# A change to a kernel

A Trainium2 kernel in raw Bass. Each change is traced through the code before it is run; then its result is given, and at the end why.

## The inputs

From the reference program:

~~~python
D_MODEL = 2048
BATCH = 1
SEQ = 256
DEPTH = 1
N_HEADS = 16
QK_NOPE_DIM = 128
QK_ROPE_DIM = 64
V_HEAD_DIM = 128
Q_LORA_RANK = 768
KV_LORA_RANK = 512
CONV_CHANNELS = D_MODEL
CONV_WIDTH = 31
CONV_PAD = CONV_WIDTH // 2
D_FF = 5632
ROPE_THETA = 10000.0
NORM_EPS = 1e-6
Q_BLOCK = 128
POS_OFFSET_MAX = 1024
COLS_CONV = 2 * CONV_CHANNELS
COLS_QDOWN = Q_LORA_RANK
COLS_KVDOWN = KV_LORA_RANK
COLS_KROPE = QK_ROPE_DIM
COLS_GATE_CONV = D_MODEL
COLS_GATE_MLA = D_MODEL
IN_COLS = COLS_CONV + COLS_QDOWN + COLS_KVDOWN + COLS_KROPE + COLS_GATE_CONV + COLS_GATE_MLA
IN_SPLITS = list(np.cumsum([COLS_CONV, COLS_QDOWN, COLS_KVDOWN, COLS_KROPE, COLS_GATE_CONV]).tolist())
kernel_name = "hybrid_conformer_mla_gated_encoder"
~~~

The reference program's inputs, by name, type and shape:

~~~text
x: float32 [1, 256, 2048]
positions: int32 [1, 256]
ffn1_norm_g: float32 [1, 2048]
ffn1_w_gate: float32 [1, 2048, 5632]
ffn1_w_up: float32 [1, 2048, 5632]
ffn1_w_down: float32 [1, 5632, 2048]
mix_norm_g: float32 [1, 2048]
w_in: float32 [1, 2048, 9536]
conv_w_dw: float32 [1, 31, 2048]
conv_b_dw: float32 [1, 2048]
conv_ln_g: float32 [1, 2048]
conv_ln_b: float32 [1, 2048]
conv_w_pw_out: float32 [1, 2048, 2048]
mla_q_norm_g: float32 [1, 768]
mla_w_uq: float32 [1, 768, 3072]
mla_kv_norm_g: float32 [1, 512]
mla_w_ukv: float32 [1, 512, 4096]
mla_w_o: float32 [1, 2048, 2048]
w_out: float32 [1, 2048, 2048]
ffn2_norm_g: float32 [1, 2048]
ffn2_w_gate: float32 [1, 2048, 5632]
ffn2_w_up: float32 [1, 2048, 5632]
ffn2_w_down: float32 [1, 5632, 2048]
final_norm_g: float32 [2048]
~~~

## The kernel

This version passes the check below. Parts that the changes do not touch are left out, as marked.

~~~python
from contextlib import ExitStack
import numpy as np
import concourse.bass as bass
from concourse import mybir
F32 = mybir.dt.float32
F32R = mybir.dt.float32r
I32 = mybir.dt.int32
ALU = mybir.AluOpType
ACT = mybir.ActivationFunctionType
AX = mybir.AxisListType
P = 128
T = 256
D = 2048
KT = D // P
D_FF = 5632
FT = D_FF // P
N_HEADS = 16
PAIRS = N_HEADS // 2
ROPE = 64
KV_RANK = 512
Q_RANK = 768
KVT = KV_RANK // P
QT = Q_RANK // P
TAPS = 31
# ... lines 25 to 28 left out
WIDE = 512
# ... lines 30 to 36 left out
class Group:
    def __init__(self, kind, stage, i, width, deep, u0):
        self.kind, self.stage, self.i, self.width, self.deep, self.u0 = kind, stage, i, width, deep, u0
        self.n = deep // DEEP
        self.last = u0 + self.n - 1
        self.pair = 0
        self.act_before = 0
        self.dve_before = 0
        self.turn = 0
        self.turns = 0
class Turn:
    def __init__(self, hi_before, lo_before, hi, lo):
# ... lines 49 to 55 stand in the diff
    def __init__(self):
        self.groups, self.turns, self.units = [], [], []
        self.u = self.acts = self.dves = self.his = self.los = 0
        for i in range(11):
            self.add("gate", "ffn1_up", i, WIDE, KT)
            self.add("up", "ffn1_up", i, WIDE, KT)
        for i in range(4):
            self.add("resid" , "ffn1_down", i, WIDE, FT)
        for i in range(4):
            self.add("glu_gate", "conv_in", i, WIDE, KT)
            self.add("glu", "conv_in", i, WIDE, KT)
        self.add("kv", "latents", 0, WIDE, KT)
# ... lines 68 to 74 stand in the diff
            self.add("sig_mla", "mla_gate", i, WIDE, KT)
        for i in range(2):
            self.add("qrope", "q_rope", i, WIDE, QT)
        self.heads = self.u
        for g in range(PAIRS):
# ... lines 80 to 86 stand in the diff
            self.add("mla", "mla_out", i, WIDE, KT)
        self.fore_turn = self.more_turns(8, 1, 0)
        self.back_turn = self.more_turns(8, 2, 0)
        for i in range(4):
            self.add("merge", "conv_out", i, WIDE, KT)
        for i in range(4):
            self.add("resid", "w_out", i, WIDE, KT)
        for i in range(11):
            self.add("gate", "ffn2_up", i, WIDE, KT)
            self.add("up", "ffn2_up", i, WIDE, KT)
        for i in range(4):
            self.add("final", "ffn2_down", i, WIDE, FT)
        self.ends = {g.last: n for n, g in enumerate(self.groups)}
        self.starts = {g.u0: n for n, g in enumerate(self.groups)}
        self.turn_at = {g.last + TURN_AFTER.get(g.kind, 2): n for n, g in enumerate(self.groups) if g.turns}
        pair = 0
        for n, g in enumerate(self.groups):
            if n == self.first_mla:
                pair = 0
            g.pair = pair
            pair = (pair + 1) % 3
    def add(self, kind, stage, i, width, deep):
        g = Group(kind, stage, i, width, deep, self.u)
        g.act_before, g.dve_before = self.acts, self.dves
        if kind in ON_ACT:
# ... lines 112 to 114 left out
        if kind in TURNS:
            n, hi, lo = TURNS[kind]
# ... lines 117 to 122 left out
    def more_turns(self, n, hi, lo):
        first = len(self.turns)
        for _ in range(n):
            self.turns.append(Turn(self.his, self.los, hi, lo))
            self.his += hi
            self.los += lo
        return first
# ... lines 130 to 133 left out
def encoder(nc, streams, xt_in, x_in, pos_in, gains_in, final_in, taps_in, const_in, freq_in, out):
    plan = Plan()
    groups, turns, units = plan.groups, plan.turns, plan.units
    n_units = len(units)
    H0 = plan.heads
    M0 = plan.at("mla_out")
    with ExitStack() as ctx:
        def sb(name, shape, dt=F32, stack=ctx):
            return stack.enter_context(nc.sbuf_tensor(name, shape, dt))
        def sem(name):
            return ctx.enter_context(nc.semaphore(name))
        raw = sb("raw", [P, SLOTS, UNIT])
# ... lines 146 to 152 stand in the diff
        pos_i = sb("pos_i", [P, 2], I32)
        pos_f = sb("pos_f", [P, 2])
        freq = sb("freq", [P, 2, ROPE])
        trig = sb("trig", [P, 2, 2, ROPE])
        sums = sb("sums", [P, 8, 2, 4])
# ... lines 158 to 163 left out
        rstd_q = sb("rstd_q", [P, 2])
        rstd_ln = sb("rstd_ln", [P, 2])
        neg_mean = sb("neg_mean", [P, 2])
        row_max = sb("row_max", [P, 2, 2])
        row_sum = sb("row_sum", [P, 2, 2])
# ... lines 169 to 175 stand in the diff
        laps = sb("laps", [P, 2, 2, ROPE], F32, outs)
        outs.close()
        prod = sb("prod", [P, 2, WIDE])
        opened = sb("opened", [P, 2, WIDE])
        conv_squares = opened[:, :, :].rearrange("p a b -> p (a b)")
        active = prod[:, :, :].rearrange("p a (b t) -> p (a b) t", b=2)
        sb("before_hidden", [P, 240])
        outs = ExitStack()
        hidden = sb("hidden", [P, FT, 2, T], F32R, outs)
        final_gain = sb("final_gain", [P, D], F32, outs)
        outs.close()
        outs = ExitStack()
        x0_squares = sb("x0_squares", [P, 2, D], F32, outs)
        sb("before_xt", [P, FT * 2 * T - KT * T - 2 * D], F32, outs)
        xt = sb("xt", [P, KT, T], F32, outs)
        outs.close()
        padded = sb("padded", [P, KT, T + 2 * PAD])
        conv = padded[:, :, PAD:PAD + T]
        sb("before_attn", [P, 32])
        outs = ExitStack()
# ... lines 196 to 205 stand in the diff
        cq_raw = sb("cq_raw", [P, 2, Q_RANK], F32, outs)
        kr = sb("kr", [P, 2, ROPE], F32, outs)
        kr_cos = sb("kr_cos", [P, 2, ROPE], F32, outs)
        kr_sin = sb("kr_sin", [P, 2, ROPE], F32, outs)
        k_rot = sb("k_rot", [P, 2, 2, ROPE], F32, outs)
        outs.close()
        sig_mla = sb("sig_mla", [P, 2, D])
        outs = ExitStack()
        conv_tok = sb("conv_tok", [P, 2, D], F32, outs)
# ... lines 215 to 224 stand in the diff
            gain[name] = gains[:, at:at + n, :]
            at += n
        bank = [ctx.enter_context(nc.psum_tensor(f"bank{n}", [P, WIDE], F32)) for n in range(6)]
        turned_bank = [ctx.enter_context(nc.psum_tensor(f"turned{n}", [P, WIDE], F32)) for n in range(2)]
        q_bank, k_bank, v_bank, out_bank = bank[0], bank[1], bank[2], bank[3]
# ... lines 230 to 234 left out
        xt_loaded = [sem(f"xt_loaded{j}") for j in range(KT // DEEP)]
# ... lines 236 to 241 left out
        unit_used = sem("unit_used")
# ... lines 243 to 245 left out
        turn_hi = sem("turn_hi")
        turn_lo = sem("turn_lo")
# ... lines 248 to 259 left out
        angle_step = sem("angle_step")
        angle_ready = sem("angle_ready")
        trig_ready = sem("trig_ready")
        cleared = sem("cleared")
        tap_made = sem("tap_made")
# ... lines 265 to 270 stand in the diff
        scores_ready = sem("scores_ready")
        max_step = sem("max_step")
        max_ready = sem("max_ready")
        exp_ready = sem("exp_ready")
        inv_ready = sem("inv_ready")
# ... lines 276 to 296 left out
        def turn_freed(n):
            t = turns[n]
            return (turn_lo, t.lo_before + t.lo) if t.lo else (turn_hi, t.hi_before + t.hi)
# ... lines 300 to 303 left out
        NEXT_GAIN = {"ffn1_down": "mix", "w_out": "ffn2"}
        FACTOR = {"ffn1_down": 0.5, "w_out": 1.0, "ffn2_down": 0.5}
        KV_END, Q_END = plan.stage("latents")[0].last, plan.stage("latents")[2].last
        MIX_END = plan.stage("ffn1_down")[-1].last
        FFN2_END = plan.stage("w_out")[-1].last
        D1 = plan.at("ffn1_down")
        TAIL = n_units - SLOTS
        HALF = D // 2
        BY_DVE = 1216
        X0_AT, OPEN_AT = 12, 16
        FORE, BACK = M0 + 6, M0 + 21
# ... lines 315 to 321 stand in the diff
            return t % 3 != 1
        def taps_made(n):
            return 4 * sum(by_scalar(m % TAPS) for m in range(n + 1))
        def taps_done(n):
# ... lines 326 to 329 left out
        def _(sp):
# ... lines 331 to 335 left out
            def load_xt(u):
                k = slice(DEEP * u, DEEP * (u + 1))
# ... lines 338 to 350 left out
            for u in range(KT // DEEP, n_units):
                if u == plan.at("ffn2_up") + 8:
                    sp.wait_ge(unit_used, plan.at("ffn2_up"))
                    sp.dma_start(final_gain[:, :], final_in).then_inc(final_loaded, 16)
                load(u)
                if X0_AT - 4 <= u < X0_AT:
                    cols = slice(WIDE * (u - X0_AT + 4), WIDE * (u - X0_AT + 5))
                    sp.dma_start(x[:, :, cols], x_in[:, :, cols]).then_inc(x_loaded, 16)
# ... lines 359 to 362 left out
            for n in range(2):
                cols = slice(BY_DVE // 2 * n, BY_DVE // 2 * (n + 1))
                sp.wait_ge(out_by_dve, n + 2)
                sp.dma_start(out[:, 1, cols], x[:, 1, cols]).then_inc(stored, 16)
            sp.wait_ge(stored, 80)
        @block.scalar
        def _(act):
            def round_unit(u):
# ... lines 371 to 373 left out
                if u >= SLOTS:
                    act.wait_ge(unit_used, u + 1 - SLOTS)
                act.activation(w_hi[:, j, 0:n], raw[:, j, 0:n], ACT.Copy).then_inc(hi_ready, 1)
# ... lines 377 to 380 left out
            def square(src, dst, acc, kept=1):
# ... lines 382 to 384 left out
                act.activation(dst, src, ACT.Square, accum_out=acc).then_inc(squared, 1)
            def finish(n):
                g = groups[n]
                cols = columns_of(g)
                if g.kind in ("gate", "glu_gate"):
                    func = ACT.Silu if g.kind == "gate" else ACT.Sigmoid
                    act.wait_ge(unit_used, g.last + 1)
# ... lines 392 to 398 left out
                elif g.kind in ("sig_conv", "sig_mla"):
                    dst = sig_conv if g.kind == "sig_conv" else sig_mla
                    act.wait_ge(unit_used, g.last + 1)
                    act.wait_ge(factor_ready, STAT["mix"])
                    if g.kind == "sig_mla":
                        act.wait_ge(turned, plan.k_turn + 1)
# ... lines 405 to 407 left out
                elif g.kind in ("resid", "final"):
                    stat = STAT[NEXT_STAT[g.stage]]
                    for tt in range(2):
                        act.wait_ge(by_dve, g.dve_before + tt + 1)
                        square(x[:, tt, cols], opened[:, tt, :], sums[:, stat, tt, g.i:g.i + 1])
                elif g.kind == "kv":
# ... lines 414 to 416 left out
                elif g.kind == "q1":
# ... lines 418 to 420 left out
            def take_turns(n):
                g = groups[n]
                for b in range(g.turns):
                    t = turned_bank[(g.turn + b) % 2]
# ... lines 425 to 432 stand in the diff
                        for r in range(2):
                            act.activation(dst[:, k + r, 0, :], pair[:, r, :], ACT.Copy,
# ... lines 435 to 442 stand in the diff
                    act.activation(c_q[:, 4 + r, 0, :], turned_bank[plan.q_turn % 2][:, r * T:(r + 1) * T], ACT.Copy,
                                   scale=gain["q"][:, 4 + r, :]).then_inc(turn_hi, 1)
                t = turned_bank[plan.k_turn % 2]
                act.wait_ge(turned, plan.k_turn + 1)
# ... lines 447 to 453 stand in the diff
                    return
                if t == 0:
                    g = plan.stage("conv_in")[2 * i + 1]
                    act.wait_ge(turn_hi, turns[g.turn + 1].hi_before + 1)
                    act.wait_ge(cleared, 4)
                    if n:
                        act.wait_ge(tap_done, taps_done(n - 1))
                    for r in range(4):
                        m = 4 * i + r
                        act.activation(conv_acc[:, r, :], padded[:, m, 0:T], ACT.Identity, scale=taps[:, m, 0:1],
# ... lines 464 to 480 left out
            def attend_scale(p):
                for j in range(2):
                    act.wait_ge(inv_ready, 2 * p + j + 1)
                    for q in range(2):
                        cols = slice(q * T, (q + 1) * T)
                        act.activation(probs[:, j, cols], probs[:, j, cols], ACT.Copy,
                                       scale=row_inv[:, j, q:q + 1]).then_inc(probs_ready, 1)
            def attend_turn(p):
                for j in range(2):
                    n = plan.probs_turn + 2 * p + j
                    act.wait_ge(turned, n + 1)
                    act.activation(probs_t[:, j, :], turned_bank[n % 2][:, :], ACT.Copy).then_inc(turn_hi, 1)
            def attend_out(p):
                act.wait_ge(value_summed, p + 1)
                if p == 4:
# ... lines 496 to 512 stand in the diff
                act.wait_ge(turned, t + 1)
                act.activation(conv_tok[:, tt, WIDE * i:WIDE * (i + 1)], turned_bank[t % 2][:, :], ACT.Copy,
                               accum_out=sums[:, 0, tt, i:i + 1]).then_inc(turn_hi, 1)
            def deviate(i):
# ... lines 517 to 522 left out
            def back(n):
# ... lines 524 to 527 left out
                for r in range(2):
                    k = 2 * n + r
                    act.activation(active[:, k % 4, :], turned_bank[t % 2][:, r * T:(r + 1) * T], ACT.Silu,
                                   scale=gain["ln_g"][:, k, :], bias=gain["ln_b"][:, k, :]).then_inc(turn_hi, 1)
            act.wait_ge(table_input, 1)
            act.activation(table[:, :], total[:, :], ACT.Copy).then_inc(table_loaded, 1)
            for u in range(n_units):
                s, part = (u - H0) // 4 - 1, (u - H0) % 4
                if part == 0 and 1 <= s <= PAIRS:
                    attend_exp(s - 1)
                if u == 0:
                    act.wait_ge(first_loaded, 16)
                    act.activation(w_hi[:, 0, 0:WIDE], raw[:, 0, 0:WIDE], ACT.Copy).then_inc(first_hi, 1)
                    act.wait_ge(gains_loaded, 16)
                if u < KT // DEEP:
                    act.wait_ge(xt_loaded[u], 16)
                    for k in range(DEEP * u, DEEP * (u + 1)):
                        act.activation(h[:, k, 0, :], xt[:, k, :], ACT.Copy, scale=gain["ffn1"][:, k, :]).then_inc(xt_hi, 1)
                if u == 0:
                    act.wait_ge(raw_loaded[0], 16)
                    act.activation(w_hi[:, 0, WIDE:UNIT], raw[:, 0, WIDE:UNIT], ACT.Copy).then_inc(hi_ready, 1)
# ... lines 549 to 570 left out
                    act.activation(trig[:, :, :, :].rearrange("p a b c -> p (a b c)"),
                                   trig[:, :, :, :].rearrange("p a b c -> p (a b c)"), ACT.Sin).then_inc(trig_ready, 1)
                for n in range(taps_due(u), taps_due(u + 1)):
                    make_tap(n)
                if part == 0 and 1 <= s <= PAIRS:
# ... lines 576 to 581 stand in the diff
                    keep_values(s)
                if part == 3 and 1 <= s <= PAIRS:
                    attend_turn(s - 1)
                if FORE <= u - AHEAD < FORE + 8:
                    fore(u - AHEAD - FORE)
# ... lines 587 to 602 left out
            for tt in range(2):
# ... lines 604 to 609 left out
                cols = slice((HALF, BY_DVE)[tt], D)
                act.activation(x[:, tt, cols], x[:, tt, cols], ACT.Copy, scale=rstd[:, tt:tt + 1]).then_inc(out_by_act, 1)
# ... lines 612 to 614 left out
        def _(pe):
            def multiply(dst, fixed, moving, first, last):
                fixed_hi, fixed_lo = fixed
                moving_hi, moving_lo = moving
                pe.matmul(dst, fixed_hi, moving_hi, start=first, stop=False)
                pe.matmul(dst, fixed_hi, moving_lo, start=False, stop=False)
                return pe.matmul(dst, fixed_lo, moving_hi, start=False, stop=last)
            def turn(n, src, first_column):
                if n > 1:
                    pe.wait_ge(*turn_freed(n - 2))
                for r in range(2):
                    for tt in range(2):
                        c = first_column + r * P
                        last = pe.transpose(turned_bank[n % 2][:, r * T + tt * P:r * T + (tt + 1) * P],
                                            src[:, tt, c:c + P], identity[:, :])
                last.then_inc(turned, 1)
# ... lines 631 to 648 left out
            def late_turns():
# ... lines 650 to 654 left out
                for tt in range(2):
                    last = pe.transpose(turned_bank[n % 2][:, tt * P:(tt + 1) * P],
# ... lines 657 to 678 left out
            def wait_stationary(g, k):
                if g.stage == "ffn1_up":
                    pe.wait_ge(xt_lo, k + 2)
                elif g.stage in ("ffn1_down", "ffn2_down"):
                    pe.wait_ge(turn_lo, low_turned(g.stage[:4] + "_up", ("up",), k))
                elif g.stage == "conv_in":
                    pe.wait_ge(turn_lo, low_turned("ffn1_down", ("resid",), k))
                elif g.stage == "q_rope":
                    t = turns[plan.q_turn]
                    pe.wait_ge(turn_lo, t.lo_before + t.lo)
# ... lines 689 to 692 left out
                elif g.stage == "w_out":
                    pe.wait_ge(turn_lo, low_turned("conv_out", ("merge",), k))
                elif g.stage == "ffn2_up":
                    pe.wait_ge(turn_lo, low_turned("w_out", ("resid",), k))
            def wide_unit(u, g):
# ... lines 698 to 703 left out
                for r in range(DEEP):
# ... lines 705 to 709 left out
                    for tt in range(2):
                        tokens = slice(tt * P, (tt + 1) * P)
                        last = multiply(banks(g)[tt][:, 0:w], (fixed[:, k, 0, tokens], fixed[:, k, 1, tokens]), moving,
                                        k == 0, k == g.deep - 1)
                last.then_inc(unit_used, 1)
            def last_units():
                g = groups[-1]
                for tt in range(2):
                    tokens = slice(tt * P, (tt + 1) * P)
                    for u in range(TAIL, n_units):
                        if tt == 0:
                            pe.wait_ge(lo_ready, u + 1)
                        for r in range(DEEP):
                            k = DEEP * (u - g.u0) + r
                            cols = slice(r * WIDE, (r + 1) * WIDE)
                            last = multiply(banks(g)[tt][:, :], (hidden[:, k, 0, tokens], hidden[:, k, 1, tokens]),
                                            (w_hi[:, u % SLOTS, cols], w_lo[:, u % SLOTS, cols]), False, k == g.deep - 1)
                        if tt == 1:
                            last.then_inc(unit_used, 1)
                    if tt == 0:
                        last.then_inc(first_tile_done, 1)
            def attend_scores(p):
# ... lines 732 to 738 stand in the diff
                    pe.wait_ge(*freed(groups[plan.first_mla - 3]))
                for j in range(2):
# ... lines 741 to 748 stand in the diff
                    n = plan.probs_turn + 2 * p + j
                    pe.wait_ge(*turn_freed(n - 2))
                    pe.wait_ge(probs_ready, 4 * p + 2 * j + 2)
                    for q in range(2):
                        for k in range(2):
                            last = pe.transpose(turned_bank[n % 2][:, k * T + q * P:k * T + (q + 1) * P],
                                                probs[:, j, q * T + k * P:q * T + (k + 1) * P], identity[:, :])
                    last.then_inc(turned, 1)
            def attend_values(p):
                pe.wait_ge(v_copied, p + 1)
                if p:
                    pe.wait_ge(head_hi, 2 * p)
                    pe.wait_ge(head_lo, 2 * p)
# ... lines 762 to 772 stand in the diff
                return w_hi[:, u % SLOTS, cols], w_lo[:, u % SLOTS, cols]
            def head_pair(s):
                u = H0 + 4 * s
                if s:
                    attend_scores(s - 1)
                pe.wait_ge(q_copied, s) if s else pe.wait_ge(*freed(groups[plan.first_mla - 2]))
                for j in range(2):
                    pe.wait_ge(lo_ready, u + j + 1)
                    for k in range(QT):
                        last = multiply(q_bank[:, j * T:(j + 1) * T], block_of(u + j, k),
                                        (c_q[:, k, 0, :], c_q[:, k, 1, :]), k == 0, k == QT - 1)
                    last.then_inc(unit_used, 1)
# ... lines 785 to 789 left out
                pe.wait_ge(k_copied, s) if s else pe.wait_ge(*freed(groups[plan.first_mla - 2]))
                for j in range(2):
                    for k in range(KVT):
                        last = multiply(k_bank[:, j * T:(j + 1) * T], block_of(u + 2, KVT * j + k),
                                        (c_kv[:, k, 0, :], c_kv[:, k, 1, :]), k == 0, k == KVT - 1)
                last.then_inc(unit_used, 1)
                pe.wait_ge(lo_ready, u + 4)
                pe.wait_ge(v_copied, s) if s else pe.wait_ge(*freed(groups[plan.first_mla - 1]))
                slot = (u + 3) % SLOTS
                for tt in range(2):
                    tokens = slice(tt * P, (tt + 1) * P)
                    for k in range(KVT):
                        cols = slice(2 * P * k, 2 * P * (k + 1))
                        last = multiply(v_bank[:, tt * T:(tt + 1) * T], (c_kv[:, k, 0, tokens], c_kv[:, k, 1, tokens]),
                                        (w_hi[:, slot, cols], w_lo[:, slot, cols]), k == 0, k == KVT - 1)
                last.then_inc(unit_used, 1)
# ... lines 806 to 810 left out
            def fore(n):
# ... lines 812 to 815 left out
                for r in range(4):
                    last = pe.transpose(turned_bank[t % 2][:, r * P:(r + 1) * P],
                                        conv[:, 4 * i + r, tt * P:(tt + 1) * P], identity[:, :])
                last.then_inc(turned, 1)
# ... lines 820 to 850 left out
        def _(dve):
# ... lines 852 to 888 left out
            def finish(n):
# ... lines 890 to 892 left out
                b, cols = banks(g), columns_of(g)
# ... lines 894 to 911 left out
                elif g.kind == "q0":
                    for tt in range(2):
                        dve.tensor_scalar(cq_raw[:, tt, 0:WIDE], b[tt][:, :], rstd[:, tt:tt + 1], None,
                                          ALU.mult).then_inc(by_dve, 1)
                elif g.kind == "q1":
                    n = Q_RANK - WIDE
                    for tt in range(2):
                        dve.tensor_scalar(kr[:, tt, :], b[tt][:, n:n + ROPE], rstd[:, tt:tt + 1], None,
                                          ALU.mult).then_inc(key_step, 1)
                        dve.tensor_scalar(cq_raw[:, tt, WIDE:Q_RANK], b[tt][:, 0:n], rstd[:, tt:tt + 1], None,
                                          ALU.mult).then_inc(by_dve, 1)
                elif g.kind == "qrope":
                    rotate_queries(g, b)
                elif g.kind == "mla":
                    for tt in range(2):
                        dve.tensor_tensor(sig_mla[:, tt, cols], b[tt][:, :], sig_mla[:, tt, cols],
                                          ALU.mult).then_inc(by_dve, 1)
                elif g.kind == "merge":
                    for tt in range(2):
                        dve.tensor_tensor(sig_conv[:, tt, cols], b[tt][:, :], sig_conv[:, tt, cols],
                                          ALU.mult).then_inc(by_dve, 1)
# ... lines 933 to 936 left out
            def rotate_queries(g, b):
# ... lines 938 to 941 left out
                for tt in range(2):
                    src, cosines, sines = heads_of(b[tt][:, :]), heads_of(prod[:, tt, :]), heads_of(opened[:, tt, :])
                    sin, cos = trig[:, tt, 0, :], trig[:, tt, 1, :]
                    dve.tensor_tensor(cosines, src, cos[:, None, :].to_broadcast((P, 8, ROPE)),
                                      ALU.mult).then_inc(query_step, 1)
                    dve.tensor_tensor(sines[:, :, 0:half], src[:, :, half:ROPE],
                                      sin[:, None, 0:half].to_broadcast((P, 8, half)), ALU.mult).then_inc(query_step, 1)
                    dve.tensor_tensor(sines[:, :, half:ROPE], src[:, :, 0:half],
                                      sin[:, None, half:ROPE].to_broadcast((P, 8, half)), ALU.mult).then_inc(by_dve, 1)
# ... lines 951 to 954 left out
            def rotate_keys():
                half = ROPE // 2
                dve.wait_ge(trig_ready, 1)
                dve.wait_ge(key_step, 2)
                dve.tensor_tensor(kr_cos[:, :, :], kr[:, :, :], trig[:, :, 1, :], ALU.mult).then_inc(key_step, 1)
                dve.tensor_tensor(kr_sin[:, :, 0:half], kr[:, :, half:ROPE], trig[:, :, 0, 0:half],
                                  ALU.mult).then_inc(key_step, 1)
                dve.tensor_tensor(kr_sin[:, :, half:ROPE], kr[:, :, 0:half], trig[:, :, 0, half:ROPE],
                                  ALU.mult).then_inc(key_step, 1)
# ... lines 964 to 966 left out
            def take_turns(n):
                g = groups[n]
                for b in range(g.turns):
                    t = turns[g.turn + b]
                    if not t.lo:
# ... lines 972 to 979 stand in the diff
                    else:
                        dst, col = {"kv": (c_kv, "kv"), "q1": (c_q, "q"), "resid": (h, NEXT_GAIN.get(g.stage))}[g.kind]
                        dve.wait_ge(turn_hi, t.hi_before + t.hi)
                        for r in range(2):
                            dve.scalar_tensor_tensor(out=dst[:, k + r, 1, :], in0=pair[:, r, :], scalar=gain[col][:, k + r, :],
                                                     in1=dst[:, k + r, 0, :], op0=ALU.mult,
                                                     op1=ALU.subtract).then_inc(turn_lo, 1)
            def take_late_turns():
                dve.wait_ge(turn_hi, turns[plan.q_turn].hi_before + 2)
                for r in range(2):
# ... lines 990 to 1000 stand in the diff
                dve.tensor_copy(pos_f[:, :], pos_i[:, :]).then_inc(pos_float, 1)
                dve.wait_ge(pos_float, 1)
                for tt in range(2):
                    dve.tensor_scalar(angle[:, tt, :, :], freq[:, :, :], pos_f[:, tt:tt + 1], None,
                                      ALU.mult).then_inc(angle_step, 1)
                dve.wait_ge(angle_step, 2)
                for n, shift in enumerate((0.0, 0.25)):
                    dve.tensor_scalar(laps[:, :, n, :], angle[:, :, n, :], 1.0 / (2.0 * np.pi), shift,
                                      ALU.mult, ALU.add).then_inc(angle_step, 1)
                dve.wait_ge(angle_step, 4)
                linked(dve.tensor_scalar(laps[:, :, :, :], laps[:, :, :, :], ROUNDER, ROUNDER, ALU.add, ALU.subtract))
            def reduced_angles():
                src = angle
                for c in TWO_PI_PARTS:
                    linked(dve.scalar_tensor_tensor(out=trig[:, :, :, :], in0=laps[:, :, :, :], scalar=-c,
                                                    in1=src[:, :, :, :], op0=ALU.mult, op1=ALU.add))
# ... lines 1017 to 1020 left out
            def take_tap(n):
# ... lines 1022 to 1024 left out
                if by_scalar(t):
# ... lines 1026 to 1028 left out
                    dst = conv[:, 4 * i:4 * i + 4, :] if t == TAPS - 1 else conv_acc
                    dve.tensor_tensor(dst, conv_acc, conv_prod[made % 2], ALU.add).then_inc(tap_done, 1)
# ... lines 1031 to 1033 left out
                for r in range(4):
                    m = 4 * i + r
                    dve.scalar_tensor_tensor(out=conv_acc[:, r, :], in0=padded[:, m, t:t + T], scalar=taps[:, m, t:t + 1],
                                             in1=conv_acc[:, r, :], op0=ALU.mult, op1=ALU.add).then_inc(tap_done, 1)
            def attend_max(p):
                for j in range(2):
                    dve.wait_ge(scores_ready, 2 * p + j + 1)
                    dve.tensor_reduce(row_inv[:, j, :], scores[j][:, :].rearrange("p (q k) -> p q k", q=2), AX.X,
                                      ALU.max).then_inc(max_step, 1)
                    dve.wait_ge(max_step, 2 * p + j + 1)
                    dve.tensor_scalar(row_max[:, j, :], row_inv[:, j, :], -SOFTMAX_SCALE, None,
                                      ALU.mult).then_inc(max_ready, 1)
            def attend_inv(p):
                for j in range(2):
# ... lines 1048 to 1058 stand in the diff
                    dve.tensor_tensor(attn[:, 2 * p + j, 1, :], out_bank[:, j * T:(j + 1) * T], attn[:, 2 * p + j, 0, :],
                                      ALU.subtract).then_inc(head_lo, 1)
            def mean_of_channels():
                last = turns[plan.fore_turn + 7]
                dve.wait_ge(turn_hi, last.hi_before + 1)
                linked(dve.tensor_reduce(total[:, :], sums[:, 0, :, :], AX.X, ALU.add))
                dve.tensor_scalar(neg_mean[:, :], total[:, :], -1.0 / D, None, ALU.mult).then_inc(mean_ready, 1)
            def scale_channels():
                dve.wait_ge(mean_ready, 1)
                for i in range(4):
                    for tt in range(2):
                        part = conv_tok[:, tt, WIDE * i:WIDE * (i + 1)]
                        dve.tensor_scalar(part, part, neg_mean[:, tt:tt + 1], rstd_ln[:, tt:tt + 1], ALU.add,
                                          ALU.mult).then_inc(ln_scaled, 1)
            def split_channels(n):
                t = turns[plan.back_turn + n]
                dve.wait_ge(turn_hi, t.hi_before + 2)
                two = active[:, 2 * (n % 2):2 * (n % 2) + 2, :]
                dve.tensor_scalar(h[:, 2 * n:2 * n + 2, 0, :], two, 1.0, None, ALU.mult).then_inc(ln_hi, 1)
                dve.wait_ge(ln_hi, n + 1)
                dve.tensor_tensor(h[:, 2 * n:2 * n + 2, 1, :], two, h[:, 2 * n:2 * n + 2, 0, :],
                                  ALU.subtract).then_inc(ln_lo, 1)
            dve.memset(total[:, :], 0.0).then_inc(table_input, 1)
            dve.wait_ge(gains_loaded, 16)
            for u in range(n_units):
                s, part = (u - H0) // 4 - 1, (u - H0) % 4
                if u < KT // DEEP:
                    for k in range(DEEP * u, DEEP * (u + 1)):
                        dve.wait_ge(xt_hi, k + 1)
                        dve.scalar_tensor_tensor(out=h[:, k, 1, :], in0=xt[:, k, :], scalar=gain["ffn1"][:, k, :],
                                                 in1=h[:, k, 0, :], op0=ALU.mult, op1=ALU.subtract).then_inc(xt_lo, 1)
                        if k == 0:
                            dve.wait_ge(first_hi, 1)
                            dve.tensor_tensor(w_lo[:, 0, 0:WIDE], raw[:, 0, 0:WIDE], w_hi[:, 0, 0:WIDE],
                                              ALU.subtract).then_inc(first_lo, 1)
                if part == 0 and 1 <= s <= PAIRS:
                    attend_max(s - 1)
                if u == 0:
                    dve.wait_ge(hi_ready, 1)
                    dve.tensor_tensor(w_lo[:, 0, WIDE:UNIT], raw[:, 0, WIDE:UNIT], w_hi[:, 0, WIDE:UNIT],
                                      ALU.subtract).then_inc(lo_ready, 1)
# ... lines 1100 to 1117 left out
                for name, end, parts, dim, dst in (("mix", MIX_END, 4, D, rstd), ("kv", KV_END, 1, KV_RANK, rstd_kv),
# ... lines 1119 to 1121 left out
                    if u == end + AHEAD + 1:
                        factor(name, dst)
                if u == KV_END + AHEAD + 1:
                    for tt in range(2):
                        dve.tensor_scalar(prod[:, tt, :], prod[:, tt, :], rstd_kv[:, tt:tt + 1], None,
                                          ALU.mult).then_inc(scaled, 1)
                if u == Q_END + AHEAD:
                    rotate_keys()
                if u == Q_END + AHEAD + 1:
                    for tt in range(2):
                        dve.tensor_scalar(cq_raw[:, tt, :], cq_raw[:, tt, :], rstd_q[:, tt:tt + 1], None,
                                          ALU.mult).then_inc(scaled, 1)
                for n in range(taps_due(u - 1), taps_due(u)):
                    take_tap(n)
                if part == 0 and 1 <= s <= PAIRS:
                    attend_inv(s - 1)
                if part == 1 and 0 <= s < PAIRS:
# ... lines 1139 to 1144 stand in the diff
                    variance("ln", 4, D)
                if u == FORE + AHEAD + 12:
                    factor("ln", rstd_ln)
                    scale_channels()
                if BACK <= u - AHEAD < BACK + 8:
                    split_channels(u - AHEAD - BACK)
                for g in plan.stage("ffn2_down")[:3]:
                    if u == g.last + 8:
                        dve.wait_ge(final_loaded, 16)
                        dve.wait_ge(squared, SQUARED["ffn2"] + 2 * (g.i + 1))
                        for tt in range(2):
                            part_of_x = x[:, tt, columns_of(g)]
                            dve.scalar_tensor_tensor(out=part_of_x, in0=part_of_x, scalar=-0.5, in1=final_gain[:, columns_of(g)],
                                                     op0=ALU.mult, op1=ALU.mult).then_inc(gained, 1)
            g = groups[-1]
            for tt in range(2):
                n = STAT["final"] + tt
                one = slice(tt, tt + 1)
                dve.wait_ge(*((first_tile_done, 1), (unit_used, n_units))[tt])
                part_of_x = x[:, tt, columns_of(g)]
                dve.scalar_tensor_tensor(out=prod[:, tt, :], in0=banks(g)[tt][:, :], scalar=FACTOR[g.stage], in1=part_of_x,
                                         op0=ALU.mult, op1=ALU.add).then_inc(by_dve, 1)
                dve.wait_ge(by_dve, g.dve_before + tt + 1)
                dve.scalar_tensor_tensor(out=part_of_x, in0=prod[:, tt, :], scalar=-0.5, in1=final_gain[:, columns_of(g)],
                                         op0=ALU.mult, op1=ALU.mult).then_inc(gained, 1)
                dve.wait_ge(squared, SQUARED["final"] - 1 + tt)
                linked(dve.tensor_reduce(total[:, one], sums[:, STAT["final"], tt, :], AX.X, ALU.add))
                dve.tensor_scalar(var[:, one], total[:, one], 1.0 / D, EPS, ALU.mult, ALU.add).then_inc(var_ready, 1)
# ... lines 1173 to 1176 left out
                dve.scalar_tensor_tensor(out=rstd[:, one], in0=root[:, one], scalar=-3.0, in1=rstd[:, one],
                                         op0=ALU.add, op1=ALU.mult).then_inc(factor_ready, 1)
                dve.wait_ge(factor_ready, n)
                dve.wait_ge(gained, 7 + tt)
                for cols in ((slice(0, HALF),), (slice(0, BY_DVE // 2), slice(BY_DVE // 2, BY_DVE)))[tt]:
                    dve.tensor_scalar(x[:, tt, cols], x[:, tt, cols], rstd[:, one], None, ALU.mult).then_inc(out_by_dve, 1)
# ... lines 1183 to 1203 left out
def kernel(**inputs):
# ... lines 1205 to 1210 left out
    conv_a, conv_g, q_down, kv_down, k_rope, gate_conv, gate_mla = (
# ... lines 1212 to 1222 left out
        "q_rope": column_groups(query_rope),
# ... lines 1224 to 1245 left out
    rows = np.stack([inverse * np.where(place < half, -1.0, 1.0), inverse], 0).astype(np.float32)
# ... lines 1247 to 1260 left out
~~~

## The check

Each version is built for the chip and then run in the instruction-level simulator with its race detector on. The run must end, and the outputs must be finite and agree with the reference within bounds. A version can fail by a data race, a semaphore race, a deadlock, NaN or inf, wrong values, a read of memory that it has not written, or a refusal by the build. The simulator fills memory that was never written with NaN and refuses most reads of bytes that still belong to an earlier tile. The race detector takes semaphore waits and drains, with what follows from them, as order. Queue order serves between TensorE's matmuls and transposes, except in the row-tile case below; on another engine it does not order a compute instruction's write after an earlier compute instruction's read, whatever the distance. It also counts as data races, when nothing orders them, two engines on one PSUM bank and 32-partition quadrant, reads included; two matmuls from different row tiles of one tiling mode into one bank and quadrant; and two Pool instructions in which different Q7 cores both read or both write the same 16 partitions, the cores being counted from each operand's start partition. A wait on an engine's compute instruction covers its earlier compute instructions. Most reads of SBUF or PSUM bytes last written under another tensor's name are refused, padding included.

## Change 1, to the kernel above

~~~diff
--- before.py
+++ after.py
@@ -49,7 +49,7 @@
         self.hi_before, self.lo_before, self.hi, self.lo = hi_before, lo_before, hi, lo
 ON_ACT = ("gate", "glu_gate", "sig_conv", "sig_mla")
 TURNS = {"up": (2, 1, 1), "resid": (2, 2, 2), "glu": (2, 1, 0), "kv": (2, 2, 2), "q1": (2, 2, 2),
-         "qrope": (2, 1, 0), "merge": (2, 1, 1)}
+         "qrope": (2, 1, 1), "merge": (2, 1, 1)}
 TURN_AFTER = {"kv": 4, "q1": 5}
 LATE_TURN_AFTER = 11
 class Plan:
@@ -68,7 +68,7 @@
         self.add("q0", "latents", 1, WIDE, KT)
         self.add("q1", "latents", 2, Q_RANK - WIDE + ROPE, KT)
         self.q_turn = self.more_turns(1, 2, 2)
-        self.k_turn = self.more_turns(1, 2, 0)
+        self.k_turn = self.more_turns(1, 2, 2)
         for i in range(4):
             self.add("sig_conv", "conv_gate", i, WIDE, KT)
         for i in range(4):
@@ -80,7 +80,7 @@
             self.units += [("heads", 4 * g, QT * P), ("heads", 4 * g + 1, QT * P),
                            ("heads", 4 * g + 2, 2 * KVT * P), ("heads", 4 * g + 3, 2 * KVT * P)]
         self.u += 4 * PAIRS
-        self.probs_turn = self.more_turns(2 * PAIRS, 1, 0)
+        self.probs_turn = self.more_turns(2 * PAIRS, 1, 1)
         self.acts_of_heads, self.dves_of_heads = self.acts, self.dves
         self.first_mla = len(self.groups)
         for i in range(4):
@@ -146,7 +146,17 @@
         w_hi = sb("w_hi", [P, SLOTS, UNIT], F32R)
         w_lo = sb("w_lo", [P, SLOTS, UNIT], F32R)
         x = sb("x", [P, 2, D])
-        h = sb("h", [P, KT, 2, T], F32R)
+        outs = ExitStack()
+        h = sb("h", [P, KT, 2, T], F32R, outs)
+        outs.close()
+        outs = ExitStack()
+        q_rope = sb("q_rope", [P, PAIRS, 2, T], F32R, outs)
+        q_nope = sb("q_nope", [P, 2, 2, T], F32R, outs)
+        k_nope = sb("k_nope", [P, 2, 2, T], F32R, outs)
+        probs_lo = sb("probs_lo", [P, 2, 2 * T], F32R, outs)
+        value_lo = sb("value_lo", [P, 2, 2, 2 * P], F32R, outs)
+        outs.close()
+        sb("place_of_h", [P, KT, 2, T], F32R)
         identity = sb("identity", [P, P])
         gains = sb("gains", [P, 5 * KT + QT + KVT, 1])
         taps = sb("taps", [P, KT, TAPS + 1])
@@ -169,7 +179,7 @@
         row_inv = sb("row_inv", [P, 2, 2])
         outs = ExitStack()
         probs = sb("probs", [P, 2, 2 * T], F32, outs)
-        probs_t = sb("probs_t", [P, 2, 2 * T], F32, outs)
+        probs_t = sb("probs_t", [P, 2, 2 * T], F32R, outs)
         outs.close()
         outs = ExitStack()
         angle = sb("angle", [P, 2, 2, ROPE], F32, outs)
@@ -196,10 +206,10 @@
         attn = sb("attn", [P, KT, 2, T], F32R, outs)
         outs.close()
         outs = ExitStack()
-        q_rope = sb("q_rope", [P, PAIRS, 4, T], F32, outs)
+        scratch = sb("scratch", [P, PAIRS, 4, T], F32, outs)
         outs.close()
-        conv_acc = q_rope[:, 4:8, 1, :]
-        conv_prod = (q_rope[:, 4:8, 2, :], q_rope[:, 4:8, 3, :])
+        conv_acc = scratch[:, 4:8, 1, :]
+        conv_prod = (scratch[:, 4:8, 2, :], scratch[:, 4:8, 3, :])
         merged = sb("merged", [P, KT, 2, T], F32R)
         sig_conv = sb("sig_conv", [P, 2, D])
         outs = ExitStack()
@@ -215,10 +225,8 @@
         outs.close()
         c_kv = sb("c_kv", [P, KVT, 2, T], F32R)
         c_q = sb("c_q", [P, QT, 2, T], F32R)
-        k_rope = sb("k_rope", [P, 2, T])
-        q_nope = sb("q_nope", [P, 2, T])
-        k_nope = sb("k_nope", [P, 2, T])
-        value = sb("value", [P, 2, 2, 2 * P])
+        k_rope = sb("k_rope", [P, 2, 2, T], F32R)
+        value = sb("value", [P, 2, 2, 2 * P], F32R)
         gain = {}
         at = 0
         for name, n in (("ffn1", KT), ("mix", KT), ("ffn2", KT), ("ln_g", KT), ("ln_b", KT), ("q", QT), ("kv", KVT)):
@@ -265,6 +273,9 @@
         tap_done = sem("tap_done")
         key_step = sem("key_step")
         query_step = sem("query_step")
+        q_hi = sem("q_hi")
+        k_hi = sem("k_hi")
+        v_hi = sem("v_hi")
         q_copied = sem("q_copied")
         k_copied = sem("k_copied")
         v_copied = sem("v_copied")
@@ -315,7 +326,7 @@
         CONV0, QR0 = plan.at("conv_in") + 22, plan.at("q_rope")
         N_TAPS = 4 * TAPS
         def taps_due(u):
-            n = int(0.85 * max(0, min(u, QR0) - CONV0)) + max(0, u - H0 - 4)
+            n = int(0.85 * max(0, min(u, QR0) - CONV0)) + int(0.65 * max(0, u - H0 - 4))
             open_groups = sum(u >= g.last + 7 for g in plan.stage("conv_in") if g.kind == "glu")
             return min(n, TAPS * open_groups, N_TAPS)
         def by_scalar(t):
@@ -425,8 +436,8 @@
                     act.wait_ge(turned, g.turn + b + 1)
                     pair = t[:, :].rearrange("p (b t) -> p b t", b=2)
                     k = 2 * b + (0 if g.kind in ("kv", "q1") else 4 * g.i)
-                    if g.kind in ("up", "merge"):
-                        dst = hidden if g.kind == "up" else merged
+                    if g.kind in ("up", "merge", "qrope"):
+                        dst = {"up": hidden, "merge": merged, "qrope": q_rope}[g.kind]
                         act.activation(dst[:, k:k + 2, 0, :], pair, ACT.Copy).then_inc(turn_hi, 1)
                     elif g.kind in ("resid", "kv", "q1"):
                         dst, col = {"kv": (c_kv, "kv"), "q1": (c_q, "q"), "resid": (h, NEXT_GAIN.get(g.stage))}[g.kind]
@@ -435,8 +446,6 @@
                                            scale=gain[col][:, k + r, :]).then_inc(turn_hi, 1)
                     elif g.kind == "glu":
                         act.activation(conv[:, k:k + 2, :], pair, ACT.Copy).then_inc(turn_hi, 1)
-                    elif g.kind == "qrope":
-                        act.activation(q_rope[:, k:k + 2, 0, :], pair, ACT.Copy).then_inc(turn_hi, 1)
             def take_late_turns():
                 act.wait_ge(turned, plan.q_turn + 1)
                 for r in range(2):
@@ -447,7 +456,7 @@
                 act.wait_ge(cleared, 4)
                 for j in range(2):
                     rows = slice(ROPE * j, ROPE * (j + 1))
-                    act.activation(k_rope[rows, j, :], t[rows, 0:T], ACT.Copy).then_inc(turn_hi, 1)
+                    act.activation(k_rope[rows, j, 0, :], t[rows, 0:T], ACT.Copy).then_inc(turn_hi, 1)
             def make_tap(n):
                 i, t = n // TAPS, n % TAPS
                 if not by_scalar(t):
@@ -496,17 +505,21 @@
                     act.wait_ge(tap_done, CONV_DONE)
                 for j in range(2):
                     act.activation(attn[:, 2 * p + j, 0, :], out_bank[:, j * T:(j + 1) * T], ACT.Copy).then_inc(head_hi, 1)
+            def keep_queries(s):
+                act.wait_ge(unit_used, H0 + 4 * s + 2)
+                if s:
+                    act.wait_ge(scores_ready, 2 * s)
+                act.activation(q_nope[:, :, 0, :], q_bank[:, :].rearrange("p (j t) -> p j t", j=2), ACT.Copy).then_inc(q_hi, 1)
             def keep_keys(s):
                 act.wait_ge(unit_used, H0 + 4 * s + 3)
                 if s:
                     act.wait_ge(scores_ready, 2 * s)
-                act.activation(k_nope[:, :, :].rearrange("p j t -> p (j t)"), k_bank[:, :], ACT.Copy).then_inc(k_copied, 1)
+                act.activation(k_nope[:, :, 0, :], k_bank[:, :].rearrange("p (j t) -> p j t", j=2), ACT.Copy).then_inc(k_hi, 1)
             def keep_values(s):
                 act.wait_ge(unit_used, H0 + 4 * s + 4)
                 if s > 1:
                     act.wait_ge(value_summed, s - 1)
-                act.activation(value[:, s % 2, :, :].rearrange("p k d -> p (k d)"), v_bank[:, :],
-                               ACT.Copy).then_inc(v_copied, 1)
+                act.activation(value[:, s % 2, :, :].rearrange("p k d -> p (k d)"), v_bank[:, :], ACT.Copy).then_inc(v_hi, 1)
             def fore(n):
                 i, tt = n // 2, n % 2
                 t = plan.fore_turn + n
@@ -576,6 +589,8 @@
                     attend_scale(s - 1)
                 if (s == PAIRS + 1 and part == 0) or (2 <= s <= PAIRS and part == 1):
                     attend_out(s - 2)
+                if part == 1 and 0 <= s < PAIRS:
+                    keep_queries(s)
                 if part == 2 and 0 <= s < PAIRS:
                     keep_keys(s)
                 if part == 3 and 0 <= s < PAIRS:
@@ -732,7 +747,7 @@
                 pe.wait_ge(q_copied, p + 1)
                 pe.wait_ge(k_copied, p + 1)
                 g = plan.stage("q_rope")[p // 4]
-                pe.wait_ge(turn_hi, turns[g.turn + p % 4 // 2].hi_before + 1)
+                pe.wait_ge(turn_lo, turns[g.turn + p % 4 // 2].lo_before + 1)
                 if p:
                     pe.wait_ge(exp_ready, 4 * p)
                 else:
@@ -741,8 +756,10 @@
                     for q in range(2):
                         cols = slice(q * P, (q + 1) * P)
                         dst = scores[j][:, q * T:(q + 1) * T]
-                        pe.matmul(dst, q_nope[:, j, cols], k_nope[:, j, :], start=True, stop=False)
-                        last = pe.matmul(dst, q_rope[:, p, 0, cols], k_rope[:, j, :], start=False, stop=True)
+                        multiply(dst, (q_nope[:, j, 0, cols], q_nope[:, j, 1, cols]),
+                                 (k_nope[:, j, 0, :], k_nope[:, j, 1, :]), True, False)
+                        last = multiply(dst, (q_rope[:, p, 0, cols], q_rope[:, p, 1, cols]),
+                                        (k_rope[:, j, 0, :], k_rope[:, j, 1, :]), False, True)
                     last.then_inc(scores_ready, 1)
             def attend_turn(p):
                 for j in range(2):
@@ -762,11 +779,13 @@
                 else:
                     pe.wait_ge(*freed(groups[plan.first_mla - 1]))
                 t = turns[plan.probs_turn + 2 * p + 1]
-                pe.wait_ge(turn_hi, t.hi_before + 1)
+                pe.wait_ge(turn_lo, t.lo_before + 1)
                 for j in range(2):
                     for k in range(2):
-                        last = pe.matmul(out_bank[:, j * T:(j + 1) * T], value[:, p % 2, k, j * P:(j + 1) * P],
-                                         probs_t[:, j, k * T:(k + 1) * T], start=(k == 0), stop=(k == 1))
+                        dims, keys = slice(j * P, (j + 1) * P), slice(k * T, (k + 1) * T)
+                        last = multiply(out_bank[:, j * T:(j + 1) * T],
+                                        (value[:, p % 2, k, dims], value_lo[:, p % 2, k, dims]),
+                                        (probs_t[:, j, keys], probs_lo[:, j, keys]), k == 0, k == 1)
                 last.then_inc(value_summed, 1)
             def block_of(u, k):
                 cols = slice(k * P, (k + 1) * P)
@@ -972,8 +991,8 @@
                         return
                     pair = turned_bank[(g.turn + b) % 2][:, :].rearrange("p (b t) -> p b t", b=2)
                     k = 2 * b + (0 if g.kind in ("kv", "q1") else 4 * g.i)
-                    if g.kind in ("up", "merge"):
-                        dst = hidden if g.kind == "up" else merged
+                    if g.kind in ("up", "merge", "qrope"):
+                        dst = {"up": hidden, "merge": merged, "qrope": q_rope}[g.kind]
                         dve.wait_ge(turn_hi, t.hi_before + 1)
                         dve.tensor_tensor(dst[:, k:k + 2, 1, :], pair, dst[:, k:k + 2, 0, :],
                                           ALU.subtract).then_inc(turn_lo, 1)
@@ -990,11 +1009,16 @@
                     dve.scalar_tensor_tensor(out=c_q[:, 4 + r, 1, :], in0=turned_bank[plan.q_turn % 2][:, r * T:(r + 1) * T],
                                              scalar=gain["q"][:, 4 + r, :], in1=c_q[:, 4 + r, 0, :], op0=ALU.mult,
                                              op1=ALU.subtract).then_inc(turn_lo, 1)
+                dve.wait_ge(turn_hi, turns[plan.k_turn].hi_before + 2)
+                for j in range(2):
+                    rows = slice(ROPE * j, ROPE * (j + 1))
+                    dve.tensor_tensor(k_rope[rows, j, 1, :], turned_bank[plan.k_turn % 2][rows, 0:T], k_rope[rows, j, 0, :],
+                                      ALU.subtract).then_inc(turn_lo, 1)
             def clear_once():
                 dve.memset(padded[:, :, 0:PAD], 0.0).then_inc(cleared, 1)
                 dve.memset(padded[:, :, PAD + T:T + 2 * PAD], 0.0).then_inc(cleared, 1)
-                dve.memset(k_rope[ROPE:P, 0, :], 0.0).then_inc(cleared, 1)
-                dve.memset(k_rope[0:ROPE, 1, :], 0.0).then_inc(cleared, 1)
+                dve.memset(k_rope[ROPE:P, 0, :, :].bitcast(F32), 0.0).then_inc(cleared, 1)
+                dve.memset(k_rope[0:ROPE, 1, :, :].bitcast(F32), 0.0).then_inc(cleared, 1)
             def laps_of_angles():
                 dve.wait_ge(small_loaded, 64)
                 dve.wait_ge(turned, plan.stage("ffn1_up")[-1].turn + 2)
@@ -1048,11 +1072,23 @@
                     dve.wait_ge(exp_ready, 4 * p + 2 * j + 2)
                     dve.reciprocal(row_inv[:, j, :], row_sum[:, j, :]).then_inc(inv_ready, 1)
             def keep_queries(s):
-                dve.wait_ge(unit_used, H0 + 4 * s + 2)
-                if s:
-                    dve.wait_ge(scores_ready, 2 * s)
-                dve.tensor_scalar(q_nope[:, :, :].rearrange("p j t -> p (j t)"), q_bank[:, :], 1.0, None,
-                                  ALU.mult).then_inc(q_copied, 1)
+                dve.wait_ge(q_hi, s + 1)
+                dve.tensor_tensor(q_nope[:, :, 1, :], q_bank[:, :].rearrange("p (j t) -> p j t", j=2), q_nope[:, :, 0, :],
+                                  ALU.subtract).then_inc(q_copied, 1)
+            def keep_keys(s):
+                dve.wait_ge(k_hi, s + 1)
+                dve.tensor_tensor(k_nope[:, :, 1, :], k_bank[:, :].rearrange("p (j t) -> p j t", j=2), k_nope[:, :, 0, :],
+                                  ALU.subtract).then_inc(k_copied, 1)
+            def keep_values(s):
+                dve.wait_ge(v_hi, s + 1)
+                hi, lo = (v[:, s % 2, :, :].rearrange("p k d -> p (k d)") for v in (value, value_lo))
+                dve.tensor_tensor(lo, v_bank[:, :], hi, ALU.subtract).then_inc(v_copied, 1)
+            def attend_turn(p):
+                for j in range(2):
+                    n = plan.probs_turn + 2 * p + j
+                    dve.wait_ge(turn_hi, turns[n].hi_before + 1)
+                    dve.tensor_tensor(probs_lo[:, j, :], turned_bank[n % 2][:, :], probs_t[:, j, :],
+                                      ALU.subtract).then_inc(turn_lo, 1)
             def split_heads(p):
                 dve.wait_ge(head_hi, 2 * p + 2)
                 for j in range(2):
@@ -1139,6 +1175,12 @@
                     keep_queries(s)
                 if (s == PAIRS + 1 and part == 0) or (2 <= s <= PAIRS and part == 1):
                     split_heads(s - 2)
+                if part == 2 and 0 <= s < PAIRS:
+                    keep_keys(s)
+                if part == 3 and 0 <= s < PAIRS:
+                    keep_values(s)
+                if part == 3 and 1 <= s <= PAIRS:
+                    attend_turn(s - 1)
                 if u == FORE + AHEAD + 8:
                     mean_of_channels()
                 if u == FORE + AHEAD + 11:
~~~

### Trace

1. The hunks, in order.
- `TURNS["qrope"]`, `k_turn` and `probs_turn` gain lo counts 1, 2 and 1; all later `lo_before` values shift.
- `h` is allocated and released. `q_rope`, `q_nope`, `k_nope`, `probs_lo` and `value_lo` (F32R) take the same bytes, and `place_of_h` holds them.
- `probs_t` becomes F32R.
- The old `q_rope` is renamed `scratch` and carries `conv_acc` and `conv_prod`.
- `k_rope` becomes [P,2,2,T] F32R, `value` becomes F32R, and the old `q_nope` and `k_nope` go.
- New semaphores: `q_hi`, `k_hi`, `v_hi`.
- `taps_due` runs at 0.65 a unit after `H0 + 4`.
- ScalarE: qrope joins the up/merge branch, the `k_rope` hi copy, a new `keep_queries`, and hi copies of keys and values.
- TensorE: scores and values use `multiply` and wait on `turn_lo`.
- VectorE: lo parts of qrope, `k_rope`, queries, keys, values and probs; memsets through `bitcast(F32)`.

2. Space. Words per partition in the overlay: `q_rope` 8·2·256 = 4096, plus four tensors of 1024, gives 8192. `h` is 16·2·256 = 8192, so the overlay fits exactly. `k_rope` grows by 512 words and the old `q_nope` and `k_nope` free 1024, so SBUF use falls by 2 KiB.

3. Does `q_rope` overwrite `h` while TensorE still reads it? `h` is the stationary operand up to `mla_gate`. ScalarE writes `q_rope` after `act.wait_ge(turned, g.turn + b + 1)`. That transpose is issued at `g.last + 2` of a q_rope group, behind every mla_gate matmul. The Trainium skill (PSUM — Partial Sum Buffer) states that matmuls start and complete in program order, so the wait covers those reads. The other overlay tensors wait on `unit_used >= H0 + ...` or on probs turns, which come later still.

4. Does `h` return too early? `split_channels(n)` writes `h` after `turn_hi` of back turn n, whose transpose is issued near `BACK = M0 + 21`. The last overlay reader is `attend_values(7)`, issued around M0. The chain is transpose, `turned`, ScalarE Silu, `turn_hi`, VectorE write. All 16 slices of `h` are rewritten (n = 0..7, two each, hi and lo) before conv_out reads them.

5. First writers. `q_rope[:, k:k+2]` has k = 2b + 4i in {0,2,4,6}, so pairs 0..7 get hi and lo. For `k_rope`, the memsets clear rows 64..127 of j=0 and rows 0..63 of j=1 in both halves. ScalarE writes the hi rows after `cleared >= 4`. VectorE writes the lo rows after `turn_hi >= hi_before + 2`. All bytes of `k_rope` get written.

6. Is the `k_rope` lo write ordered before the scores? `lo_before` of the qrope turns includes the 2 of `k_turn`. The new wait `turn_lo >= lo_before + 1` therefore covers it, since only VectorE increments `turn_lo`, in plan order. For p=0,1 the wait is turn g0+0; for p=2,3 it is g0+1; for p=7 it is the last turn. `turn_freed(k_turn)` now waits on `turn_lo`, which the two new subtractions meet.

7. Position of the qrope lo parts. The q_rope stage has two groups, and group 1 ends at H0−1. Its turns fall at `last + 2` = H0+1. VectorE's `take_turns` for it must precede the probs lo increments, the first of which is `attend_turn(0)` at s=1, part 3, u = H0+11. The call site is left out. Scores for p=4 come far later, and the plan order has about six units of room.

8. Query chain.
- s=0: ScalarE at u = H0+5 waits `unit_used >= H0+2`, copies `q_bank` and raises `q_hi` to 1. VectorE waits for 1, then reads `q_bank`. The two reads of bank 0 are ordered by `q_hi`.
- TensorE reuses the bank after `q_copied >= s`, which covers both readers.
- s=3: ScalarE waits `scores_ready >= 6`, so the reads of `q_nope` by scores of pair 2 are done. VectorE's lo write inherits this through `q_hi`.
- ScalarE's hi write at s follows VectorE's read of hi at s−1, because scores(s−1) waited `q_copied >= s`.
- Keys follow the same chain on bank 1.

9. Values. `keep_values(s)` waits `value_summed >= s-1`, so the product of pair s−2, which used slot s%2, is done. That product waited `v_copied >= s-1`, which covers VectorE's read of hi. The lo write follows through `v_hi`. Bank 2 is reused after `v_copied >= s`.

10. Probs. ScalarE writes `probs_t[:, j]` for pair p after turn n = probs_turn+2p+j. TensorE issued that turn after `turn_freed(n-2)`, now `turn_lo`, so VectorE's read of `probs_t[:, j]` for p−1 is done. The place of `attend_values(p-1)` in `head_pair` is left out. `probs_lo` inherits, through `turn_hi`, the same order against it that `probs_t` has. `attend_values(p)` waits for the lo of turn 2p+1, which covers j=0 and both hi copies.

11. Deadlock? VectorE at u = H0+4(s+1)+part now waits on ScalarE work of the same u. ScalarE at that u waits on TensorE's `unit_used`, `scores_ready` and `turned`. TensorE needs `lo_ready` for units up to H0+4s+3 in `head_pair(s)`, which VectorE rounds at or before that u, ahead of these waits. `attend_turn(s-1)` on TensorE needs the lo of pair s−2, given at u−4. `attend_values(p)` needs lo from u = H0+4(p+2)+3. Any ScalarE wait before that must not need it: `attend_out(p)` is at s=p+2, part 1, u = H0+4(p+3)+1, later. `keep_values(s)` at part 3 needs values(s−2), whose lo came at s−1. The order closes.

12. The slower taps against `attend_out(4)`, which waits `tap_done >= CONV_DONE` at s=6, part 1, u = H0+29. All taps that ScalarE makes must be issued by then.
- Units per group: `DEEP` is left out. `UNIT` must hold 2·KVT·P = 1024 and `WIDE:UNIT` is a part, so DEEP = 2 and a KT group has 8 units.
- conv_in has 64 units, latents 24 and the gates 64, so QR0 − at(conv_in) = 152 and QR0 − CONV0 = 130.
- int(0.85·130) = 110, so 14 taps remain of 124.
- int(0.65·m) ≥ 14 needs m = 22 (14.3), so `taps_due(H0+26)` = 124.
- ScalarE issues the last tap at u = H0+25 and VectorE takes it at u = H0+26, both before H0+29. The old rate finished at H0+18.
- VectorE between H0+26 and H0+29 is not blocked by this wait, since the taps are already in its queue.

13. Banks in the scores. Group q=0 (six matmuls) finishes before q=1 starts with `start=True`. The second start clears bits only, and the finished data stays. `out_bank` j=0 likewise ends before j=1.

14. Operand rules. Each new subtraction has one PSUM input and one SBUF input, the form printed for `hidden`. The `k_rope` subtraction at j=1 starts all operands at partition 64. All matmul operands are F32R on both sides. The zeros written through `bitcast(F32)` feed an F32R matmul; the Trainium skill does not say whether the build objects to that, and zero is exact in either type. hi·hi + hi·lo + lo·hi is the split used by every other product.

15. Weighing. No fault is certain on the printed lines. The riskiest new access is the write of `q_rope` over `h`, closed by `act.wait_ge(turned, g.turn + b + 1)`. Next is the tap schedule, with three units to spare before `act.wait_ge(tap_done, CONV_DONE)`. What stays open is the memset through `bitcast(F32)` and the waits in left-out lines. The forecast is a pass.

Verdict before the run: it passes the check (chance of passing: 72 in 100).

### Result

The version passed the check. It also gave the right result on a Trainium2 chip.

## Why change 1 passed

A near version failed with a data race:

~~~text
RaceCondition: Single-core race (core 0)
WRITE(k_rope) without proper synchronization with prior op WRITE(scratch) which is Activation instruction #670, but this WRITE is only synchronized with Activation instructions through #663.
Prior Instruction I-3286 : ACT Activation wait:S[tap_done]>=125 out=[dt.float32@scratch_set+4608:[[8192, 128], [1, 256]]] in=[dt.float32@padded_set+2293:[[4576, 128], [1, 256]], 0, dt.float32@taps_set+261:[[512, 128], [1, 1]], 0] func=ActivationFunctionType.Copy  update:S[tap_made]++1
[cut]
~~~

From that version to this one (the hunks that bear on the fault; 3 others are left out):

~~~diff
--- before.py
+++ after.py
@@ -147,5 +147,15 @@
         w_lo = sb("w_lo", [P, SLOTS, UNIT], F32R)
         x = sb("x", [P, 2, D])
-        h = sb("h", [P, KT, 2, T], F32R)
+        outs = ExitStack()
+        h = sb("h", [P, KT, 2, T], F32R, outs)
+        outs.close()
+        outs = ExitStack()
+        q_rope = sb("q_rope", [P, PAIRS, 2, T], F32R, outs)
+        q_nope = sb("q_nope", [P, 2, 2, T], F32R, outs)
+        k_nope = sb("k_nope", [P, 2, 2, T], F32R, outs)
+        probs_lo = sb("probs_lo", [P, 2, 2 * T], F32R, outs)
+        value_lo = sb("value_lo", [P, 2, 2, 2 * P], F32R, outs)
+        outs.close()
+        sb("place_of_h", [P, KT, 2, T], F32R)
         identity = sb("identity", [P, P])
         gains = sb("gains", [P, 5 * KT + QT + KVT, 1])
@@ -201,11 +211,4 @@
         conv_acc = scratch[:, 4:8, 1, :]
         conv_prod = (scratch[:, 4:8, 2, :], scratch[:, 4:8, 3, :])
-        outs = ExitStack()
-        q_rope = sb("q_rope", [P, PAIRS, 2, T], F32R, outs)
-        k_rope = sb("k_rope", [P, 2, 2, T], F32R, outs)
-        q_nope = sb("q_nope", [P, 2, 2, T], F32R, outs)
-        k_nope = sb("k_nope", [P, 2, 2, T], F32R, outs)
-        probs_lo = sb("probs_lo", [P, 2, 2 * T], F32R, outs)
-        outs.close()
         merged = sb("merged", [P, KT, 2, T], F32R)
         sig_conv = sb("sig_conv", [P, 2, D])
@@ -223,5 +226,6 @@
         c_kv = sb("c_kv", [P, KVT, 2, T], F32R)
         c_q = sb("c_q", [P, QT, 2, T], F32R)
-        value = sb("value", [P, 2, 2, 2, 2 * P], F32R)
+        k_rope = sb("k_rope", [P, 2, 2, T], F32R)
+        value = sb("value", [P, 2, 2, 2 * P], F32R)
         gain = {}
         at = 0
~~~

The weak point is where the new hi/lo attention buffers lie. The rule comes from the code and the message: a compute instruction may write a buffer over reused SBUF bytes only after a wait or an explicit drain covers their last user.

In the near version, `q_rope` and `k_rope` were allocated after `scratch` was released, so they shared its bytes. `q_rope` took words 0..4095 and `k_rope` words 4096..5119. `conv_prod[0]` is `scratch[:, 4:8, 2, :]`, starting at 4·1024 + 512 = 4608, the `scratch_set+4608` of I-3286. The offset `taps_set+261` is 8·32 + 5, so tap 67 of 124: the convolution was still running. Word 4608 is `k_rope[:, 1, 0, :]`, so the racing write is likely ScalarE's `act.activation(k_rope[rows, j, 0, :], ...)` for j = 1. Later taps would likely overwrite `k_rope` as well (not run). In the original kernel `q_rope` used index 0 and the taps indices 1 to 3, which are disjoint.

This version gives `k_rope` its own allocation and lays the other five buffers, 8192 words, over `h`. `act.wait_ge(turned, g.turn + b + 1)` protects the first write of `q_rope`: that transpose follows the `mla_gate` matmuls, and the Trainium skill (PSUM — Partial Sum Buffer) states that matmuls complete in program order.

The trace in hindsight. The forecast was right. Step 3 decided it, with step 2 showing the overlay fits `h` exactly. One detail of step 11 is false: its place for `attend_out(p)`, part 1 at u = H0+4(p+3)+1, holds for p up to 6 only. The clause `s == PAIRS + 1 and part == 0` puts `attend_out(7)` at u = H0+40, one unit after the lo of pair 7 at H0+39, so the order still closes.

Steps 3, 4, 7, 10 and 11 rested on left-out lines: the last reader of `h`, and the positions of the turns, of `attend_values` and of the rounding. Step 12 inferred `DEEP` = 2; on that value its counts (110, 14, H0+26, H0+29) recompute. The trace never asked whether a new buffer overlaps `conv_acc` or `conv_prod`, where the near version broke; here none does. The build and the chip run settle the doubt about the memsets through `bitcast(F32)`.

To carry over. When new buffers are laid over released SBUF bytes, add up each buffer's offset, name every view still in use at those words (here `conv_acc` and `conv_prod`), and find the wait that puts the first new write after the last old access. A buffer written early, like `k_rope`, needs bytes that are already free at that point.
